# A change to a kernel

A Trainium2 kernel in Tile for eight cores. Each change is traced through the code before it is run; then its result is given, and at the end why.

## The inputs

From the reference program:

~~~python
D_MODEL = 1024
BATCH = 1
SEQ = 1024
DEPTH = 1
N_HEADS = 16
N_KV_GROUPS = 2
HEADS_PER_GROUP = N_HEADS // N_KV_GROUPS
HEAD_DIM = 64
NSA_WIDTH = N_HEADS * HEAD_DIM
KV_WIDTH = N_KV_GROUPS * HEAD_DIM
CMP_BLOCK = 32
CMP_STRIDE = 16
CMP_HIDDEN = 256
SEL_BLOCK = 64
N_SELECT = 8
WINDOW = 512
Q_BLOCK = 128
CONV_WIDTH = D_MODEL
CONV_KERNEL = 31
REL_BUCKETS = 32
REL_MAX_DIST = 128
EPS = 1e-6
MASK_VALUE = -1e30
FORCE_SCORE = 1e6
IN_WIDTH = NSA_WIDTH + 6 * KV_WIDTH + 3 * N_HEADS + NSA_WIDTH + 3 * CONV_WIDTH + 2 * D_MODEL
kernel_name = "hybrid_conformer_conv_nsa_gated_block"
_first_inputs = setup_float32
_narrow_inputs = setup_float32
~~~

The reference program's inputs, by name, type and shape, before any split over the cores:

~~~text
x: bfloat16 [1, 1024, 1024]
norm_in_g: bfloat16 [1, 1024]
w_in: bfloat16 [1, 1024, 7984]
pos_ck: bfloat16 [1, 32, 64]
w_ck1: bfloat16 [1, 2048, 256]
w_ck2: bfloat16 [1, 256, 64]
pos_cv: bfloat16 [1, 32, 64]
w_cv1: bfloat16 [1, 2048, 256]
w_cv2: bfloat16 [1, 256, 64]
rel_bias: bfloat16 [32, 16]
conv_w: bfloat16 [1, 31, 1024]
conv_b: bfloat16 [1, 1024]
conv_ln_g: bfloat16 [1, 1024]
conv_ln_b: bfloat16 [1, 1024]
w_conv_proj: bfloat16 [1, 1024, 1024]
w_nsa_proj: bfloat16 [1, 1024, 1024]
w_out: bfloat16 [1, 1024, 1024]
norm_f_g: bfloat16 [1024]
~~~

## The kernel

This version passes the check below. Parts that the changes do not touch are left out, as marked.

~~~python
import numpy as np
import concourse.bass as bass
import concourse.tile as tile
from concourse import mybir
F32 = mybir.dt.float32
F16 = mybir.dt.float16
BF = mybir.dt.bfloat16
ALU = mybir.AluOpType
ACTF = mybir.ActivationFunctionType
AX = mybir.AxisListType
ALL = ("core_a", "core_b", "hbm")
GROUPS = [list(range(8))]
BIG = 60000.0
def input_shard_spec():
    return {
        "conv_w": (None, None, ALL),
        "conv_b": (None, ALL),
        "rel_bias": (None, ALL),
    }
def _bucket(rel):
    rel = np.asarray(rel)
    r = np.maximum(rel, 0)
    relf = np.maximum(r, 1).astype(np.float32)
    large = 16 + (np.log(relf / np.float32(16)) / np.float32(np.log(128 / 16)) * np.float32(16)).astype(np.int32)
    large = np.minimum(large, 31)
    return np.where(r < 16, r, large)
def _consts():
# ... lines 28 to 49 left out
    c["ohc"] = ohc
    e = np.zeros((128, 128))
    for pp in range(128):
        e[pp, : 128 - pp] = -BIG
    c["edge"] = e
    kc = np.zeros((17, 1024))
    kc[0] = 1.0
    for j in range(16):
        kc[1 + j, 64 * j:64 * j + 64] = 256.0
    c["kconst"] = kc
    keep = np.zeros((128, 4, 16))
    add = np.zeros((128, 4, 16))
    for b in range(4):
        for p in range(128):
# ... lines 64 to 73 left out
def kernel(tc: tile.TileContext, ins: dict, outs: list) -> None:
    nc = tc.nc
    out = outs[0]
    C = _consts()
    import ml_dtypes
    d_eye = nc.inline_tensor(np.concatenate([C["idb"]], 1).astype(np.float32), name="d_eye")
    d_eyeb = nc.inline_tensor(C["idb"].astype(ml_dtypes.bfloat16), name="d_eyeb")
    d_f16 = nc.inline_tensor(np.concatenate([C["idb"], C["j256"], C["edge"]], 1).astype(np.float16), name="d_f16")
    d_oh = nc.inline_tensor(np.concatenate([C["oht"], C["ohc"]], 1).astype(ml_dtypes.bfloat16), name="d_oh")
    d_kc = nc.inline_tensor(C["kconst"].astype(np.float16), name="d_kc")
    d_ka = nc.inline_tensor(C["keepadd"].astype(np.float32), name="d_ka")
    d_vec = nc.dram_tensor("d_vec", [2, 384], F16, kind="Internal")
    pid = nc.sync.partition_id()
    pidv = nc.vector.partition_id()
    w_in = ins["w_in"]
    import contextlib
    with contextlib.ExitStack() as es:
        cp = es.enter_context(tc.sbuf_pool(name="cp", bufs=1))
        wk = es.enter_context(tc.sbuf_pool(name="wk", bufs=2))
# ... lines 93 to 95 left out
        def PB(name="pb"):
            return pbig.tile([128, 1024], F32, name=name, tag="pb")
        def PJ(name="pj"):
            return pj.tile([128, 512], F32, name=name, tag="pj")
        def TPb(dt):
            return ptp.tile([128, 4, 128], dt, name="tp", tag="pj")
        def PO():
            return po.tile([128, 256], F32, name="po", tag="pj")
        eye32 = cp.tile([128, 128], F32, name="eye32")
        eyeb = cp.tile([128, 128], BF, name="eyeb")
        cf16 = cp.tile([128, 384], F16, name="cf16")
        ohs = cp.tile([33, 896], BF, name="ohs")
        ka = cp.tile([128, 129], F32, name="ka")
        rb = cp.tile([33, 2], BF, name="rb")
        b31 = cp.tile([128, 2], BF, name="b31")
        stk = cp.tile([128, 128], BF, name="stk")
        xn = cp.tile([128, 8, 1024], BF, name="xn", tag="xn")
# ... lines 113 to 118 left out
        nc.gpsimd.dma_start(out=stk[8:16, :], in_=ins["conv_ln_g"][0].rearrange("(k p) -> k p", p=128))
        nc.gpsimd.dma_start(out=stk[16:24, :], in_=ins["conv_ln_b"][0].rearrange("(k p) -> k p", p=128))
        nc.gpsimd.dma_start(out=stk[24:55, :], in_=ins["conv_w"][0])
        nc.gpsimd.dma_start(out=stk[55:56, :], in_=ins["conv_b"][:, :])
        nc.gpsimd.dma_start(out=stk[56:72, :], in_=ins["pos_ck"][0].rearrange("(i two) d -> i (two d)", two=2))
        nc.gpsimd.dma_start(out=stk[72:88, :], in_=ins["pos_cv"][0].rearrange("(i two) d -> i (two d)", two=2))
        nc.gpsimd.dma_start(out=rb[0:32, :], in_=ins["rel_bias"][:, :])
        nc.gpsimd.dma_start(out=b31[:], in_=ins["rel_bias"][31:32, :].broadcast_to([128, 2]))
        nc.gpsimd.dma_start(out=ohs[:], in_=d_oh[:])
        nc.gpsimd.dma_start(out=eye32[:], in_=d_eye[:])
        nc.gpsimd.dma_start(out=cf16[:], in_=d_f16[:])
        nc.gpsimd.dma_start(out=ka[:], in_=d_ka[:])
        eyeh = cf16[:, 0:128]
        j256 = cf16[:, 128:256]
        edge = cf16[:, 256:384]
        W = cp.tile([128, 8, 1288], BF, name="W", tag="W")
        W48 = cp.tile([128, 8, 3, 16], BF, name="W48")
        wsrc = w_in[0].rearrange("(k p) n -> p k n", p=128)
        g64 = (pid // 4) * 64
        h128 = pid * 128
        def ldw(dst, off, n):
            nc.sync.dma_start(out=W[:, :, dst:dst + n], in_=wsrc[:, :, bass.ds(off, n)])
        wkv = cp.tile([128, 2, 16, 256], BF, name="wkv", tag="wkv")
        wc1 = wkv[:, 0]
        wv1 = wkv[:, 1]
        wc2 = cp.tile([128, 2, 64], BF, name="wc2")
        wv2 = cp.tile([128, 2, 64], BF, name="wv2")
# ... lines 146 to 148 left out
        nc.sync.dma_start(out=wc1, in_=ins["w_ck1"][0].rearrange("(i p) n -> p i n", p=128))
        nc.sync.dma_start(out=wv1, in_=ins["w_cv1"][0].rearrange("(i p) n -> p i n", p=128))
        nc.sync.dma_start(out=wc2[:], in_=ins["w_ck2"][0].rearrange("(i p) n -> p i n", p=128))
        nc.sync.dma_start(out=wv2[:], in_=ins["w_cv2"][0].rearrange("(i p) n -> p i n", p=128))
        ldw(256, g64 + 1280, 64)
        ldw(320, g64 + 1536, 64)
# ... lines 155 to 159 left out
        ss = cp.tile([128, 8], F32, name="ss")
        rstd = cp.tile([128, 8], F32, name="rstd")
        rsh = cp.tile([128, 8], F32, name="rsh")
        xT = cp.tile([128, 8, 1024], BF, name="xT", tag="xT")
        for b in range(8):
            sq = wk.tile([128, 1024], BF, name="sq", tag="sq")
# ... lines 166 to 173 left out
        mhalf = cp.tile([128, 128], F32, name="mhalf")
        nc.vector.memset(mhalf[:], -0.5)
        stT = cp.tile([128, 128], F32, name="stT")
        tp = TPb(BF)
        nc.tensor.transpose(tp[:, 0, :], stk[:], eyeb[:])
        nc.vector.tensor_copy(stT[:], tp[:, 0, :])
        posb = cp.tile([128, 32], BF, name="posb")
        nc.vector.tensor_copy(posb[:], stT[:, 56:88])
        gk = lambda k: stT[:, k:k + 1]
        tp = PJ()
        nc.tensor.matmul(tp[0:2, 0:384], rb[:], ohs[:, 0:384], start=True, stop=True)
        vecs = cp.tile([2, 384], F16, name="vecs")
        nc.vector.tensor_copy(vecs[:], tp[0:2, 0:384])
        nc.gpsimd.dma_start(out=d_vec[:], in_=vecs[:])
        T = cp.tile([128, 2, 256], F16, name="T")
        for h in range(2):
            nc.gpsimd.dma_start(out=T[:, h, :], in_=bass.AP(d_vec[:].tensor, h * 384, [[1, 128], [1, 256]]))
        Tc = cp.tile([128, 2, 128], F32, name="Tc")
        tcp = PO()
        tc3 = tcp[:, 0:256].rearrange("p (h m) -> p h m", h=2)
        rbb = lambda n: bass.AP(rb[:].tensor, rb[:].offset, [list(rb[:].ap[0]), [1, 2], [0, n]])
        oc = lambda rel0: ohs[:, 384 + rel0 + 160:384 + rel0 + 160 + 128]
        nc.tensor.matmul(tc3[:, :, 0:48], oc(160), rbb(48), start=True, stop=True)
        for m in range(-8, 7):
            nc.tensor.matmul(tc3[:, :, m + 56:m + 57], oc(-16 * m - 31), rbb(1), start=True, stop=True)
        nc.tensor.matmul(tc3[:, :, 63:128], oc(-143), rbb(65), start=True, stop=True)
        nc.vector.tensor_copy(Tc[:], tc3)
        nc.gpsimd.tensor_scalar(rstd[:], ss[:], 1.0 / 1024, 1e-6, ALU.mult, ALU.add)
        nc.gpsimd.tensor_tensor(rstd[:], rstd[:], mhalf[:, 0:8], ALU.pow)
        nc.vector.tensor_scalar(rsh[:], rstd[:], 0.5, None, ALU.mult)
        ones32 = cp.tile([128, 128], F32, name="ones32")
        nc.vector.memset(ones32[:], 1.0)
        rbp = PB()
        for b in range(8):
            dg = wk.tile([128, 128], F32, name="dg", tag="dg")
            nc.vector.tensor_scalar(dg[:], eye32[:], rstd[:, b:b + 1], None, ALU.mult)
            nc.tensor.matmul(rbp[:, b * 128:(b + 1) * 128], ones32[:], dg[:], start=True, stop=True)
        RB = cp.tile([128, 1024], F32, name="RB")
        nc.scalar.copy(RB[:], rbp[:])
        whi = cp.tile([128, 8, 256], BF, name="whi")
        wlo = cp.tile([128, 8, 192], BF, name="wlo")
        for k in range(8):
            nc.vector.tensor_scalar(whi[:, k, :], W[:, k, 0:256], gk(k), None, ALU.mult)
            nc.vector.scalar_tensor_tensor(wlo[:, k, :], W[:, k, 0:192], gk(k), whi[:, k, 0:192], ALU.mult, ALU.subtract)
        def scale_w(a, b):
            for k in range(8):
                nc.vector.tensor_scalar(W[:, k, a:b], W[:, k, a:b], gk(k), None, ALU.mult)
        H = lambda half: slice(half * 512, half * 512 + 512)
        def proj(col, n=128, w=W):
            ps = PB()
            for half in range(2):
                for k in range(8):
                    nc.tensor.matmul(ps[:, H(half)], w[:, k, col:col + n], xT[:, k, H(half)], start=(k == 0), stop=(k == 7))
            return ps
        ps = PB()
        for half in range(2):
# ... lines 230 to 234 left out
        t32 = wk.tile([128, 1024], F32, name="t32", tag="t32", bufs=1)
        nc.vector.tensor_tensor(t32[:], ps[:], RB[:], ALU.mult)
        khi = cp.tile([128, 1024], F16, name="khi")
        klo = cp.tile([128, 1024], F16, name="klo")
        vst = cp.tile([128, 1024], F16, name="vst")
        nc.vector.tensor_copy(khi[0:64, :], t32[0:64, :])
        nc.vector.tensor_tensor(klo[0:64, :], t32[0:64, :], khi[0:64, :], ALU.subtract)
        nc.vector.tensor_copy(khi[64:128, 0:1023], khi[0:64, 1:1024])
        nc.vector.tensor_copy(klo[64:128, 0:1023], klo[0:64, 1:1024])
        nc.scalar.copy(vst[0:64, :], t32[64:128, :])
        nc.scalar.copy(vst[64:128, 0:1023], t32[64:128, 1:1024])
        tap = lambda t, i: bass.AP(t[:].tensor, t[:].offset + 2 * i, [list(t[:].ap[0]), [16, 63]])
        pbias = PO()
        for kv, w1 in ((0, wc1), (1, wv1)):
            for ht in range(2):
# ... lines 250 to 252 left out
        pbs = cp.tile([128, 4], F32, name="pbs")
        nc.vector.tensor_copy(pbs[:], pbias[:, 0:4])
        kcm = cp.tile([128, 64], F32, name="kcm")
        vcm = cp.tile([128, 64], F16, name="vcm")
# ... lines 257 to 259 left out
        for kv in range(2):
            for ht in range(2):
# ... lines 262 to 270 left out
                z = wk.tile([128, 63], F32, name="z", tag="z")
                nc.vector.tensor_scalar(z[:], ph[:, 0:63], pbs[:, kv * 2 + ht:kv * 2 + ht + 1], None, ALU.add)
                th = wk.tile([128, 63], F32, name="th", tag="th")
                nc.scalar.activation(th[:], z[:], ACTF.Tanh, scale=0.5)
                s2 = wk.tile([128, 63], F32, name="s2", tag="s2")
                nc.vector.scalar_tensor_tensor(s2[:], th[:], 1.0, z[:], ALU.add, ALU.mult)
                hi = cp.tile([128, 63], F16, name=f"hh{kv}{ht}")
                nc.vector.tensor_copy(hi[:], s2[:])
                lo = None
                if kv == 0:
                    lo = cp.tile([128, 63], F16, name=f"hl{ht}")
                    nc.vector.tensor_tensor(lo[:], s2[:], hi[:], ALU.subtract)
                hid[kv, ht] = (hi, lo)
        wc2d = cp.tile([128, 2, 128], BF, name="wc2d")
# ... lines 285 to 301 left out
        ps = PB()
        for half in range(2):
            for k in range(8):
                nc.tensor.matmul(ps[:, H(half)], whi[:, k, 0:128], xT[:, k, H(half)], start=(k == 0), stop=False)
            for k in range(8):
                nc.tensor.matmul(ps[:, H(half)], wlo[:, k, 0:128], xT[:, k, H(half)], start=False, stop=(k == 7))
        q32 = cp.tile([128, 1024], F32, name="q32")
        nc.vector.scalar_tensor_tensor(q32[:], ps[:], 0.125, RB[:], ALU.mult, ALU.mult)
        qw = [cp.tile([96, 1024], F16, name=f"qw{h}") for h in range(2)]
        qs = [cp.tile([96, 1024], F16, name=f"qs{h}") for h in range(2)]
        for h in range(2):
            nc.scalar.copy(qw[h][0:64, :], q32[64 * h:64 * h + 64, :])
            nc.vector.tensor_copy(qs[h][0:64, :], qw[h][0:64, :])
        for h in range(2):
            bc = wk.tile([128, 32], F16, name="bc", tag="bc")
            nc.vector.memset(bc[:], 0.0)
            nc.vector.tensor_copy(bc[:, 0:1], b31[:, h:h + 1])
            tp = TPb(F16)
            nc.tensor.transpose(tp[0:32, 0, :], bc[:], eyeh)
            for b in range(8):
                nc.scalar.copy(qw[h][64:96, b * 128:(b + 1) * 128], tp[0:32, 0, :])
            nc.vector.tensor_copy(qs[h][64:96, 0:512], qw[h][64:96, 0:512])
        pnh = []
        imps = []
        oc_ps = None
        impf = cp.tile([128, 64], F32, name="impf")
        for h in range(2):
            L = PJ()
# ... lines 330 to 333 left out
            Ls = wk.tile([128, 8, 64], F32, name="Ls", tag="Ls")
            tcw = bass.AP(Tc[:].tensor, Tc[:].offset + h * 128, [list(Tc[:].ap[0]), [8, 8], [1, 64]])
            nc.vector.tensor_tensor(Ls[:], L[:].rearrange("p (s c) -> p s c", s=8), tcw, ALU.add)
            mx = wk.tile([128, 8], F32, name="mx", tag="mx")
# ... lines 338 to 341 left out
            sm = wk.tile([128, 8], F32, name="sm", tag="sm")
            s4 = wk.tile([128, 8, 16], F32, name="s4", tag="s4")
# ... lines 344 to 346 left out
            rc = wk.tile([128, 8], F32, name="rc", tag="rc")
# ... lines 348 to 350 left out
            im = impf if h == 0 else wk.tile([128, 64], F32, name="im1")
            imv = im[:].rearrange("p (s j) -> p s j", s=4)
            rc4 = rc[:, 0:4].unsqueeze(2).to_broadcast([128, 4, 16])
            qs_ = wk.tile([128, 4, 16], F32, name="qs_", tag="qs_")
# ... lines 355 to 361 left out
            pn = cp.tile([128, 8, 64], F16, name=f"pn{h}")
            nc.vector.tensor_tensor(pn[:], Ls[:], rc[:].unsqueeze(2).to_broadcast([128, 8, 64]), ALU.mult)
            pnh.append(pn)
        impe = cp.tile([128, 8, 64], F32, name="impe")
# ... lines 366 to 369 left out
        scale_w(384, 512)
        wkk = cp.tile([128, 8, 128], F16, name="wkk")
        for k in range(8):
            nc.vector.tensor_scalar(wkk[:, k, :], W[:, k, 256:384], gk(k), None, ALU.mult)
        for k in range(8):
            nc.vector.tensor_scalar(W[:, k, 512:518].rearrange("p (a b) -> p a b", a=3), W48[:, k, :, bass.ds(pidv * 2, 2)], gk(k), None, ALU.mult)
        ksel = cp.tile([81, 1024], F16, name="ksel")
        kwin = cp.tile([65, 1024], F16, name="kwin")
        nc.gpsimd.dma_start(out=ksel[64:81, :], in_=d_kc[:])
        nc.gpsimd.dma_start(out=kwin[64:65, :], in_=d_kc[0:1, :])
        ps = proj(0, w=wkk)
        nc.vector.tensor_tensor(ksel[0:64, :], ps[0:64, :], RB[0:64, :], ALU.mult)
        nc.vector.tensor_tensor(kwin[0:64, :], ps[64:128, :], RB[64:128, :], ALU.mult)
        V = cp.tile([128, 8, 128], F16, name="V")
        G = cp.tile([128, 8, 6], F32, name="G")
        for b in range(8):
            pt = PO()
            for k in range(8):
                nc.tensor.matmul(pt[:, 0:134], xT[:, k, b * 128:(b + 1) * 128], W[:, k, 384:518], start=(k == 0), stop=(k == 7))
            nc.scalar.mul(V[:, b, :], pt[:, 0:128], rstd[:, b:b + 1])
            nc.scalar.activation(G[:, b, :], pt[:, 128:134], ACTF.Tanh, scale=rsh[:, b:b + 1])
        nc.vector.tensor_scalar(G[:], G[:], 0.5, 0.5, ALU.mult, ALU.add)
        O = cp.tile([128, 8, 128], F32, name="O")
        for h in range(2):
            tp = TPb(F16)
            for i in range(4):
                nc.tensor.transpose(tp[:, i, :], pnh[h][:, 2 * i:2 * i + 2, :].rearrange("p s c -> p (s c)"), eyeh)
            pT = wk.tile([128, 4, 128], F16, name="pT", tag="pTc")
            nc.vector.tensor_copy(pT[:], tp[:, 0:4, :])
            for s in range(8):
                r0 = 64 * (s % 2)
                qb = 7 - s
                po_ = PO()
                nc.tensor.matmul(po_[:, 0:64], pT[r0:r0 + 64, s // 2, :], vcm[r0:r0 + 64, :], start=True, stop=True)
                nc.vector.tensor_scalar(O[:, qb, h * 64:(h + 1) * 64], po_[:, 0:64], G[:, qb, h:h + 1], None, ALU.mult)
        scale_w(520, 1288)
        def r4(ap):
            return ap.rearrange("p (s t) -> p s t", s=4)
        def evac(col, half, nm):
            ps = PJ()
            for k in range(8):
                nc.tensor.matmul(ps[:], W[:, k, col:col + 128], xT[:, k, H(half)], start=(k == 0), stop=(k == 7))
            t = wk.tile([128, 512], F16, name=nm, tag="ev", bufs=4)
            nc.vector.tensor_tensor(t[:], ps[:], RB[:, H(half)], ALU.mult)
            return t
        u = cp.tile([128, 1056], F16, name="u")
        nc.vector.memset(u[:, 0:32], 0.0)
        send1 = cp.tile([128, 8, 2, 128], F16, name="send1")
        recv1 = cp.tile([128, 8, 2, 128], F16, name="recv1")
        sendg = cp.tile([128, 8, 2, 128], F16, name="sendg")
        recvg = cp.tile([128, 8, 2, 128], F16, name="recvg")
        zs = cp.tile([128, 1024], F16, name="zs")
        def f_glu(half):
            av = evac(648, half, "av")
            bv = evac(776, half, "bv")
            nc.scalar.activation(bv[:], bv[:], ACTF.Tanh, scale=0.5)
            nc.vector.scalar_tensor_tensor(u[:, 32 + half * 512:544 + half * 512], bv[:], 1.0, av[:], ALU.add, ALU.mult)
        def f_silu(col, half, dst):
            zv = evac(col, half, "zv")
            zt = wk.tile([128, 512], F16, name="zt", tag="zt")
            nc.scalar.activation(zt[:], zv[:], ACTF.Tanh, scale=0.5)
            nc.vector.scalar_tensor_tensor(dst, r4(zt[:]), 1.0, r4(zv[:]), ALU.add, ALU.mult)
        def f_gate(j, half):
            mv = evac(1032 + 128 * j, half, "mv")
            nc.scalar.activation(sendg[:, half * 4:half * 4 + 4, j, :], r4(mv[:]), ACTF.Tanh, scale=0.5)
        def f_conv(half):
            pc = PJ()
            for t in range(31):
                nc.tensor.matmul(pc[:], dgs[:, t, :], u[:, half * 512 + t + 2:half * 512 + t + 2 + 512], start=(t == 0), stop=(t == 30))
            nc.scalar.activation(send1[:, half * 4:half * 4 + 4, 0, :], r4(pc[:]), ACTF.Identity, bias=stT[:, 55:56], scale=0.5)
        def a2a(dst, src, stream):
            f = "p r a t -> p r (a t)" if len(dst.shape) == 4 else "p r t -> p r t"
            d_, s_ = (dst[:].rearrange(f), src[:].rearrange(f)) if len(dst.shape) == 4 else (dst[:], src[:])
            with tc.collective(replica_groups=GROUPS, shared_outs=[dst[:]], sems=1, stream=stream) as cc:
                (recv,) = cc.sems
                inc = cc.remote_dma_broadcast_einops(d_, s_, remote_sem=recv, rearrange="R p S f -> S p R f")
                cc.wait_inc(recv, inc, acquire=[dst[:]])
        dgs = cp.tile([128, 31, 128], F16, name="dgs")
        for t in range(31):
            nc.gpsimd.tensor_scalar(dgs[:, t, :], eyeh, stT[:, 24 + t:25 + t], None, ALU.mult)
        evc = [0]
        def attend(br, h, qb, qt, kt, K, voff, k0):
            nk = (qb + 1 - k0)
            L = PB("L")
            q_ = qt[0:K, qb * 128:(qb + 1) * 128]
            n = nk * 128
            near0 = max(0, n - 256)
            toff = 256 - (n - near0)
            for c0 in range(0, n, 512):
                c1 = min(n, c0 + 512)
                extra = []
                a, b = max(c0, near0), c1
                if a < b:
                    extra.append((a, b, j256, T[:, h, toff + a - near0:toff + b - near0]))
                if br == 2 and qb >= 4 and c0 == 0:
                    extra.append((0, 128, j256, edge))
                nc.tensor.matmul(L[:, c0:c1], q_, kt[0:K, k0 * 128 + c0:k0 * 128 + c1], start=True, stop=not extra)
                for i, (a, b, l, r) in enumerate(extra):
                    nc.tensor.matmul(L[:, a:b], l, r, start=False, stop=(i == len(extra) - 1))
            nm = wk.tile([128, 1], F32, name="nm", tag="nm", bufs=6)
            nc.vector.tensor_reduce(nm[:], L[:, 0:n], AX.X, ALU.max, negate=True)
            P = wk.tile([128, 1024], F16, name="P", tag="P")
            sm = wk.tile([128, 1], F32, name="smm", tag="smm", bufs=6)
            nc.scalar.activation(P[:, 0:n], L[:, 0:n], ACTF.Exp, bias=nm[:], accum_out=sm[:])
            o_ = PO()
            for g in range(0, nk, 4):
                m = min(4, nk - g)
                tp = TPb(F16)
                for i in range(m):
                    nc.tensor.transpose(tp[:, i, :], P[:, (g + i) * 128:(g + i + 1) * 128], eyeh)
                PT = wk.tile([128, 4, 128], F16, name="PT", tag="PT", bufs=4)
                evc[0] += 1
                if evc[0] % 2 == 0:
                    nc.scalar.copy(PT[:, 0:m, :], tp[:, 0:m, :])
                else:
                    nc.vector.tensor_copy(PT[:, 0:m, :], tp[:, 0:m, :])
                for i in range(m):
                    j = g + i
                    nc.tensor.matmul(o_[:, 0:64], PT[:, i, :], V[:, k0 + j, voff:voff + 64], start=(j == 0), stop=(j == nk - 1))
            cf = wk.tile([128, 1], F32, name="cf", tag="cf", bufs=6)
            nc.vector.reciprocal(cf[:], sm[:])
            nc.vector.tensor_tensor(cf[:], cf[:], G[:, qb, br * 2 + h:br * 2 + h + 1], ALU.mult)
            ov = O[:, qb, h * 64:(h + 1) * 64]
            nc.vector.scalar_tensor_tensor(ov, o_[:, 0:64], cf[:], ov, ALU.mult, ALU.add)
        def win(qb):
            for h in range(2):
                attend(2, h, qb, qw[h], kwin, 65, 64, max(0, qb - 4))
        def sel(qb):
            for h in range(2):
                attend(1, h, qb, qs[h], ksel, 81, 0, 0)
# ... lines 500 to 511 left out
        ims = wk.tile([128, 4, 16], F32, name="ims")
# ... lines 513 to 515 left out
        for b in (3, 2, 1, 0):
            qb = 4 + b
            s = 3 - b
            pr = wk.tile([128, 16], F32, name="pr", tag="pr")
            nc.vector.tensor_tensor(pr[:], ims[:, s, :], ka[:, b * 16:(b + 1) * 16], ALU.mult)
            nc.vector.tensor_tensor(pr[:], pr[:], ka[:, 64 + b * 16:64 + (b + 1) * 16], ALU.add)
            m8 = wk.tile([128, 8], F32, name="m8", tag="m8")
            nc.vector.max(m8[:], pr[:])
            rp = wk.tile([128, 16], F32, name="rp", tag="rp")
            nc.vector.match_replace(rp[:], m8[:], pr[:], -3e6)
            pen = wk.tile([128, 2, 32], F16, name="pen", tag="pen")
            nc.vector.memset(pen[:], 0.0)
            nc.vector.tensor_tensor(rp[:], rp[:], pr[:], ALU.is_equal)
            tp = TPb(F16)
            for h in range(2):
                nc.vector.tensor_copy(pen[:, h, 0:1], b31[:, h:h + 1])
                nc.vector.tensor_scalar(pen[:, h, 1:17], rp[:], -BIG, None, ALU.mult)
                nc.tensor.transpose(tp[0:32, h, :], pen[:, h, :], eyeh)
                nc.scalar.copy(qs[h][64:96, qb * 128:(qb + 1) * 128], tp[0:32, h, :])
# ... lines 535 to 539 left out
        f_gate(1, 1)
        a2a(recvg, sendg, "a2ag")
        sel(5)
        f_silu(520, 0, r4(zs[:, 0:512]))
        f_silu(520, 1, r4(zs[:, 512:1024]))
        wcp = cp.tile([128, 8, 1024], BF, name="wcp", tag="xn")
        wo = cp.tile([128, 8, 1024], BF, name="wo", tag="wkv")
        wnp = cp.tile([128, 8, 1024], BF, name="wnp", tag="W")
        nc.sync.dma_start(out=wcp[:], in_=ins["w_conv_proj"][0].rearrange("(k p) n -> p k n", p=128))
        nc.sync.dma_start(out=wo[:], in_=ins["w_out"][0].rearrange("(k p) n -> p k n", p=128))
        xres = cp.tile([128, 1024], BF, name="xres")
        nc.sync.dma_start(out=xres[:], in_=ins["x"][0, bass.ds(h128, 128), :])
        gf = cp.tile([128, 1024], BF, name="gf")
        nc.sync.dma_start(out=gf[:], in_=ins["norm_f_g"][:].unsqueeze(0).broadcast_to([128, 1024]))
        nc.sync.dma_start(out=wnp[:], in_=ins["w_nsa_proj"][0].rearrange("(k p) n -> p k n", p=128))
        onesh = cp.tile([128, 128], F16, name="onesh")
        nc.vector.memset(onesh[:], 1.0 / 1024)
        pm = PO()
        for k in range(8):
            nc.tensor.matmul(pm[:, 0:128], onesh[:], recv1[:, k, 0, :], start=(k == 0), stop=(k == 7))
        mean = wk.tile([128, 128], F32, name="mean", bufs=1)
        nc.scalar.copy(mean[:], pm[:, 0:128])
        cen = wk.tile([128, 8, 128], F16, name="cen", tag="cen", bufs=1)
        csq = wk.tile([128, 8, 128], F16, name="csq", tag="csq", bufs=1)
        pvr = PO()
        for q in range(4):
            sl = slice(2 * q, 2 * q + 2)
            nc.gpsimd.tensor_tensor(cen[:, sl, :], recv1[:, sl, 0, :], mean[:].unsqueeze(1).to_broadcast([128, 2, 128]), ALU.subtract)
            nc.gpsimd.tensor_tensor(csq[:, sl, :], cen[:, sl, :], cen[:, sl, :], ALU.mult)
        for k in range(8):
            nc.tensor.matmul(pvr[:, 0:128], onesh[:], csq[:, k, :], start=(k == 0), stop=(k == 7))
        crs = wk.tile([128, 128], F32, name="crs", bufs=1)
        nc.scalar.copy(crs[:], pvr[:, 0:128])
        nc.gpsimd.tensor_scalar(crs[:], crs[:], 1e-6, None, ALU.add)
        nc.gpsimd.tensor_tensor(crs[:], crs[:], mhalf[:], ALU.pow)
        lnb = wk.tile([128, 8], F32, name="lnb", bufs=1)
        lng = wk.tile([128, 8], F32, name="lng", bufs=1)
        nc.gpsimd.tensor_scalar(lng[:], stT[:, 8:16], 0.5, None, ALU.mult)
        nc.gpsimd.tensor_scalar(lnb[:], stT[:, 16:24], 0.5, None, ALU.mult)
        ct = csq
        cw = wk.tile([128, 8, 128], BF, name="cw", bufs=1)
        for k in range(8):
            nc.gpsimd.tensor_tensor(cen[:, k, :], cen[:, k, :], crs[:], ALU.mult)
            nc.scalar.activation(ct[:, k, :], cen[:, k, :], ACTF.Tanh, scale=lng[:, k:k + 1], bias=lnb[:, k:k + 1])
            nc.vector.tensor_scalar(cen[:, k, :], cen[:, k, :], stT[:, 8 + k:9 + k], stT[:, 16 + k:17 + k], ALU.mult, ALU.add)
            nc.vector.scalar_tensor_tensor(ct[:, k, :], ct[:, k, :], 1.0, cen[:, k, :], ALU.add, ALU.mult)
            nc.vector.tensor_tensor(cw[:, k, :], ct[:, k, :], recv1[:, k, 1, :], ALU.mult)
        sel(4)
        m1 = wk.tile([128, 8, 128], F32, name="m1", tag="t32", bufs=1)
        for jh in range(2):
            yc = PJ()
            for j in range(4):
                for k in range(8):
                    nc.tensor.matmul(yc[:, j * 128:(j + 1) * 128], wcp[:, k, (jh * 4 + j) * 128:(jh * 4 + j + 1) * 128], cw[:, k, :], start=(k == 0), stop=(k == 7))
            nc.vector.scalar_tensor_tensor(m1[:, jh * 4:jh * 4 + 4, :], recvg[:, jh * 4:jh * 4 + 4, 0, :], 1.0, r4(yc[:]), ALU.add, ALU.mult)
        for qb in (2, 1, 0):
            win(qb)
        for qb in (3, 2, 1, 0):
            sel(qb)
        send2 = cp.tile([128, 8, 128], F16, name="send2")
        recv2 = cp.tile([128, 8, 128], F16, name="recv2")
        for qb in range(7, -1, -1):
            ob = wk.tile([128, 128], F16, name="ob", tag="ob")
            nc.scalar.copy(ob[:], O[:, qb, :])
            tp = TPb(F16)
            nc.tensor.transpose(tp[:, 0, :], ob[:], eyeh)
            nc.vector.tensor_tensor(send2[:, qb, :], tp[:, 0, :], zs[:, qb * 128:(qb + 1) * 128], ALU.mult)
        a2a(recv2, send2, "a2a2")
        mg = wk.tile([128, 8, 128], BF, name="mg", tag="csq", bufs=1)
        pf = PB()
        for jh in range(2):
            yn = PJ()
# ... lines 612 to 615 left out
            m2 = wk.tile([128, 4, 128], F32, name="m2", tag="m2")
            nc.vector.scalar_tensor_tensor(m2[:], recvg[:, js, 1, :], 1.0, r4(yn[:]), ALU.add, ALU.mult)
            nc.vector.scalar_tensor_tensor(mg[:, js, :], m1[:, js, :], 0.5, m2[:], ALU.mult, ALU.add)
        for half in range(2):
            for k in range(8):
                nc.tensor.matmul(pf[:, H(half)], mg[:, k, :], wo[:, k, H(half)], start=(k == 0), stop=(k == 7))
        y = wk.tile([128, 1024], F32, name="y", tag="t32", bufs=1)
        ysq = wk.tile([128, 1024], BF, name="ysq", tag="sq")
        fs = wk.tile([128, 4], F32, name="fs", bufs=1)
        for half in range(2):
            nc.vector.scalar_tensor_tensor(y[:, H(half)], pf[:, H(half)], 0.25, xres[:, H(half)], ALU.mult, ALU.add)
            nc.scalar.activation(ysq[:, H(half)], y[:, H(half)], ACTF.Square, accum_out=fs[:, half:half + 1])
        nc.gpsimd.tensor_tensor(fs[:, 2:3], fs[:, 0:1], fs[:, 1:2], ALU.add)
        nc.gpsimd.tensor_scalar(fs[:, 2:3], fs[:, 2:3], 1.0 / 1024, 1e-6, ALU.mult, ALU.add)
        nc.gpsimd.tensor_tensor(fs[:, 2:3], fs[:, 2:3], mhalf[:, 0:1], ALU.pow)
        yo = wk.tile([128, 1024], BF, name="yo", tag="sq")
        every = cp.tile([128, 8, 1024], BF, name="every", tag="xT")
        nc.vector.scalar_tensor_tensor(yo[:], y[:], fs[:, 2:3], gf[:], ALU.mult, ALU.mult)
        with tc.collective(replica_groups=GROUPS, shared_outs=[every[:]], sems=1, stream="fin") as cc:
            (recv,) = cc.sems
            inc = cc.remote_dma_broadcast_einops(every[:], yo[:], remote_sem=recv, repeat="R p f -> S p R f")
            cc.wait_inc(recv, inc, acquire=[every[:]])
        nc.sync.dma_start(out=out[0].rearrange("(r p) f -> p r f", p=128), in_=every[:])
~~~

## The check

Each version is built for the chip and then run in the instruction-level simulator with its race detector on. The run must end, and the outputs must be finite and agree with the reference within bounds. A version can fail by a data race, a semaphore race, a deadlock, NaN or inf, wrong values, a read of memory that it has not written, or a refusal by the build. The simulator fills memory that was never written with NaN and refuses most reads of bytes that still belong to an earlier tile. Tile gives a tile its slot at its first write; tiles of one tag take their slots in the order in which the code first writes them, while other ready work may be reordered; a deadlock over slots is found when the kernel is built.

## Change 1, to the kernel above

~~~diff
--- before.py
+++ after.py
@@ -52,10 +52,10 @@
     for pp in range(128):
         e[pp, : 128 - pp] = -BIG
     c["edge"] = e
-    kc = np.zeros((17, 1024))
+    kc = np.zeros((64, 1024))
     kc[0] = 1.0
     for j in range(16):
-        kc[1 + j, 64 * j:64 * j + 64] = 256.0
+        kc[32 + j, 64 * j:64 * j + 64] = 256.0
     c["kconst"] = kc
     keep = np.zeros((128, 4, 16))
     add = np.zeros((128, 4, 16))
@@ -124,10 +124,8 @@
         nc.gpsimd.dma_start(out=stk[72:88, :], in_=ins["pos_cv"][0].rearrange("(i two) d -> i (two d)", two=2))
         nc.gpsimd.dma_start(out=rb[0:32, :], in_=ins["rel_bias"][:, :])
         nc.gpsimd.dma_start(out=b31[:], in_=ins["rel_bias"][31:32, :].broadcast_to([128, 2]))
-        nc.gpsimd.dma_start(out=ohs[:], in_=d_oh[:])
-        nc.gpsimd.dma_start(out=eye32[:], in_=d_eye[:])
-        nc.gpsimd.dma_start(out=cf16[:], in_=d_f16[:])
-        nc.gpsimd.dma_start(out=ka[:], in_=d_ka[:])
+        nc.sync.dma_start(out=eye32[:], in_=d_eye[:])
+        nc.scalar.dma_start(out=cf16[:], in_=d_f16[:])
         eyeh = cf16[:, 0:128]
         j256 = cf16[:, 128:256]
         edge = cf16[:, 256:384]
@@ -146,6 +144,8 @@
         ldw(128, g64 + 1024, 64)
         ldw(192, g64 + 1152, 64)
         ldw(0, h128, 128)
+        nc.scalar.dma_start(out=ohs[:], in_=d_oh[:])
+        nc.scalar.dma_start(out=ka[:], in_=d_ka[:])
         nc.sync.dma_start(out=wc1, in_=ins["w_ck1"][0].rearrange("(i p) n -> p i n", p=128))
         nc.sync.dma_start(out=wv1, in_=ins["w_cv1"][0].rearrange("(i p) n -> p i n", p=128))
         nc.sync.dma_start(out=wc2[:], in_=ins["w_ck2"][0].rearrange("(i p) n -> p i n", p=128))
@@ -180,24 +180,6 @@
         posb = cp.tile([128, 32], BF, name="posb")
         nc.vector.tensor_copy(posb[:], stT[:, 56:88])
         gk = lambda k: stT[:, k:k + 1]
-        tp = PJ()
-        nc.tensor.matmul(tp[0:2, 0:384], rb[:], ohs[:, 0:384], start=True, stop=True)
-        vecs = cp.tile([2, 384], F16, name="vecs")
-        nc.vector.tensor_copy(vecs[:], tp[0:2, 0:384])
-        nc.gpsimd.dma_start(out=d_vec[:], in_=vecs[:])
-        T = cp.tile([128, 2, 256], F16, name="T")
-        for h in range(2):
-            nc.gpsimd.dma_start(out=T[:, h, :], in_=bass.AP(d_vec[:].tensor, h * 384, [[1, 128], [1, 256]]))
-        Tc = cp.tile([128, 2, 128], F32, name="Tc")
-        tcp = PO()
-        tc3 = tcp[:, 0:256].rearrange("p (h m) -> p h m", h=2)
-        rbb = lambda n: bass.AP(rb[:].tensor, rb[:].offset, [list(rb[:].ap[0]), [1, 2], [0, n]])
-        oc = lambda rel0: ohs[:, 384 + rel0 + 160:384 + rel0 + 160 + 128]
-        nc.tensor.matmul(tc3[:, :, 0:48], oc(160), rbb(48), start=True, stop=True)
-        for m in range(-8, 7):
-            nc.tensor.matmul(tc3[:, :, m + 56:m + 57], oc(-16 * m - 31), rbb(1), start=True, stop=True)
-        nc.tensor.matmul(tc3[:, :, 63:128], oc(-143), rbb(65), start=True, stop=True)
-        nc.vector.tensor_copy(Tc[:], tc3)
         nc.gpsimd.tensor_scalar(rstd[:], ss[:], 1.0 / 1024, 1e-6, ALU.mult, ALU.add)
         nc.gpsimd.tensor_tensor(rstd[:], rstd[:], mhalf[:, 0:8], ALU.pow)
         nc.vector.tensor_scalar(rsh[:], rstd[:], 0.5, None, ALU.mult)
@@ -215,9 +197,6 @@
         for k in range(8):
             nc.vector.tensor_scalar(whi[:, k, :], W[:, k, 0:256], gk(k), None, ALU.mult)
             nc.vector.scalar_tensor_tensor(wlo[:, k, :], W[:, k, 0:192], gk(k), whi[:, k, 0:192], ALU.mult, ALU.subtract)
-        def scale_w(a, b):
-            for k in range(8):
-                nc.vector.tensor_scalar(W[:, k, a:b], W[:, k, a:b], gk(k), None, ALU.mult)
         H = lambda half: slice(half * 512, half * 512 + 512)
         def proj(col, n=128, w=W):
             ps = PB()
@@ -243,6 +222,27 @@
         nc.vector.tensor_copy(klo[64:128, 0:1023], klo[0:64, 1:1024])
         nc.scalar.copy(vst[0:64, :], t32[64:128, :])
         nc.scalar.copy(vst[64:128, 0:1023], t32[64:128, 1:1024])
+        tp = PJ()
+        nc.tensor.matmul(tp[0:2, 0:384], rb[:], ohs[:, 0:384], start=True, stop=True)
+        vecs = cp.tile([2, 384], F16, name="vecs")
+        nc.vector.tensor_copy(vecs[:], tp[0:2, 0:384])
+        nc.gpsimd.dma_start(out=d_vec[:], in_=vecs[:])
+        T = cp.tile([128, 2, 256], F16, name="T")
+        for h in range(2):
+            nc.gpsimd.dma_start(out=T[:, h, :], in_=bass.AP(d_vec[:].tensor, h * 384, [[1, 128], [1, 256]]))
+        Tc = cp.tile([128, 2, 128], F32, name="Tc")
+        tcp = PO()
+        tc3 = tcp[:, 0:256].rearrange("p (h m) -> p h m", h=2)
+        rbb = lambda n: bass.AP(rb[:].tensor, rb[:].offset, [list(rb[:].ap[0]), [1, 2], [0, n]])
+        oc = lambda rel0: ohs[:, 384 + rel0 + 160:384 + rel0 + 160 + 128]
+        nc.tensor.matmul(tc3[:, :, 0:48], oc(160), rbb(48), start=True, stop=True)
+        for m in range(-8, 7):
+            nc.tensor.matmul(tc3[:, :, m + 56:m + 57], oc(-16 * m - 31), rbb(1), start=True, stop=True)
+        nc.tensor.matmul(tc3[:, :, 63:128], oc(-143), rbb(65), start=True, stop=True)
+        nc.vector.tensor_copy(Tc[:], tc3)
+        xS = cp.tile([128, 8, 1024], F16, name="xS", tag="xn")
+        for k in range(8):
+            nc.vector.scalar_tensor_tensor(xS[:, k, :], xT[:, k, :], gk(k), RB[:], ALU.mult, ALU.mult)
         tap = lambda t, i: bass.AP(t[:].tensor, t[:].offset + 2 * i, [list(t[:].ap[0]), [16, 63]])
         pbias = PO()
         for kv, w1 in ((0, wc1), (1, wv1)):
@@ -307,20 +307,15 @@
                 nc.tensor.matmul(ps[:, H(half)], wlo[:, k, 0:128], xT[:, k, H(half)], start=False, stop=(k == 7))
         q32 = cp.tile([128, 1024], F32, name="q32")
         nc.vector.scalar_tensor_tensor(q32[:], ps[:], 0.125, RB[:], ALU.mult, ALU.mult)
-        qw = [cp.tile([96, 1024], F16, name=f"qw{h}") for h in range(2)]
-        qs = [cp.tile([96, 1024], F16, name=f"qs{h}") for h in range(2)]
+        qw = [cp.tile([128, 1024], F16, name=f"qw{h}") for h in range(2)]
+        b31f = cp.tile([128, 2], F32, name="b31f")
+        nc.vector.tensor_copy(b31f[:], b31[:])
+        zc1 = cp.tile([128, 1], F32, name="zc1")
+        nc.gpsimd.memset(zc1[:], 0.0)
         for h in range(2):
+            nc.gpsimd.memset(qw[h][96:128, 0:512], 0.0)
+            nc.gpsimd.tensor_scalar(qw[h][64:96, :], zc1[64:96, :].to_broadcast([32, 1024]), b31f[64:96, h:h + 1], None, ALU.add)
             nc.scalar.copy(qw[h][0:64, :], q32[64 * h:64 * h + 64, :])
-            nc.vector.tensor_copy(qs[h][0:64, :], qw[h][0:64, :])
-        for h in range(2):
-            bc = wk.tile([128, 32], F16, name="bc", tag="bc")
-            nc.vector.memset(bc[:], 0.0)
-            nc.vector.tensor_copy(bc[:, 0:1], b31[:, h:h + 1])
-            tp = TPb(F16)
-            nc.tensor.transpose(tp[0:32, 0, :], bc[:], eyeh)
-            for b in range(8):
-                nc.scalar.copy(qw[h][64:96, b * 128:(b + 1) * 128], tp[0:32, 0, :])
-            nc.vector.tensor_copy(qs[h][64:96, 0:512], qw[h][64:96, 0:512])
         pnh = []
         imps = []
         oc_ps = None
@@ -367,27 +362,25 @@
             (recv,) = cc.sems
             inc = cc.remote_dma_broadcast_einops(impe[:], impf[:], remote_sem=recv, repeat="R p f -> S p R f")
             cc.wait_inc(recv, inc, acquire=[impe[:]])
-        scale_w(384, 512)
-        wkk = cp.tile([128, 8, 128], F16, name="wkk")
-        for k in range(8):
-            nc.vector.tensor_scalar(wkk[:, k, :], W[:, k, 256:384], gk(k), None, ALU.mult)
-        for k in range(8):
-            nc.vector.tensor_scalar(W[:, k, 512:518].rearrange("p (a b) -> p a b", a=3), W48[:, k, :, bass.ds(pidv * 2, 2)], gk(k), None, ALU.mult)
-        ksel = cp.tile([81, 1024], F16, name="ksel")
+        nc.vector.tensor_copy(W[:, :, 512:518].rearrange("p k (a b) -> p k a b", a=3), W48[:, :, :, bass.ds(pidv * 2, 2)])
+        ksel = cp.tile([128, 1024], F16, name="ksel")
         kwin = cp.tile([65, 1024], F16, name="kwin")
-        nc.gpsimd.dma_start(out=ksel[64:81, :], in_=d_kc[:])
+        nc.gpsimd.dma_start(out=ksel[64:128, :], in_=d_kc[:])
         nc.gpsimd.dma_start(out=kwin[64:65, :], in_=d_kc[0:1, :])
-        ps = proj(0, w=wkk)
-        nc.vector.tensor_tensor(ksel[0:64, :], ps[0:64, :], RB[0:64, :], ALU.mult)
-        nc.vector.tensor_tensor(kwin[0:64, :], ps[64:128, :], RB[64:128, :], ALU.mult)
+        ps = PB()
+        for half in range(2):
+            for k in range(8):
+                nc.tensor.matmul(ps[:, H(half)], W[:, k, 256:384], xS[:, k, H(half)], start=(k == 0), stop=(k == 7))
+        nc.scalar.copy(kwin[0:64, :], ps[64:128, :])
+        nc.vector.tensor_copy(ksel[0:64, :], ps[0:64, :])
         V = cp.tile([128, 8, 128], F16, name="V")
         G = cp.tile([128, 8, 6], F32, name="G")
         for b in range(8):
             pt = PO()
             for k in range(8):
-                nc.tensor.matmul(pt[:, 0:134], xT[:, k, b * 128:(b + 1) * 128], W[:, k, 384:518], start=(k == 0), stop=(k == 7))
-            nc.scalar.mul(V[:, b, :], pt[:, 0:128], rstd[:, b:b + 1])
-            nc.scalar.activation(G[:, b, :], pt[:, 128:134], ACTF.Tanh, scale=rsh[:, b:b + 1])
+                nc.tensor.matmul(pt[:, 0:134], xS[:, k, b * 128:(b + 1) * 128], W[:, k, 384:518], start=(k == 0), stop=(k == 7))
+            nc.scalar.copy(V[:, b, :], pt[:, 0:128])
+            nc.scalar.activation(G[:, 7 - b, :], pt[:, 128:134], ACTF.Tanh, scale=0.5)
         nc.vector.tensor_scalar(G[:], G[:], 0.5, 0.5, ALU.mult, ALU.add)
         O = cp.tile([128, 8, 128], F32, name="O")
         for h in range(2):
@@ -396,22 +389,19 @@
                 nc.tensor.transpose(tp[:, i, :], pnh[h][:, 2 * i:2 * i + 2, :].rearrange("p s c -> p (s c)"), eyeh)
             pT = wk.tile([128, 4, 128], F16, name="pT", tag="pTc")
             nc.vector.tensor_copy(pT[:], tp[:, 0:4, :])
+            po_ = PJ()
             for s in range(8):
                 r0 = 64 * (s % 2)
-                qb = 7 - s
-                po_ = PO()
-                nc.tensor.matmul(po_[:, 0:64], pT[r0:r0 + 64, s // 2, :], vcm[r0:r0 + 64, :], start=True, stop=True)
-                nc.vector.tensor_scalar(O[:, qb, h * 64:(h + 1) * 64], po_[:, 0:64], G[:, qb, h:h + 1], None, ALU.mult)
-        scale_w(520, 1288)
+                nc.tensor.matmul(po_[:, s * 64:(s + 1) * 64], pT[r0:r0 + 64, s // 2, :], vcm[r0:r0 + 64, :], start=True, stop=True)
+            nc.vector.tensor_tensor(O[:, :, h * 64:(h + 1) * 64], po_[:].rearrange("p (s d) -> p s d", s=8),
+                                    G[:, :, h:h + 1].to_broadcast([128, 8, 64]), ALU.mult)
         def r4(ap):
             return ap.rearrange("p (s t) -> p s t", s=4)
-        def evac(col, half, nm):
+        def projh(col, half):
             ps = PJ()
             for k in range(8):
-                nc.tensor.matmul(ps[:], W[:, k, col:col + 128], xT[:, k, H(half)], start=(k == 0), stop=(k == 7))
-            t = wk.tile([128, 512], F16, name=nm, tag="ev", bufs=4)
-            nc.vector.tensor_tensor(t[:], ps[:], RB[:, H(half)], ALU.mult)
-            return t
+                nc.tensor.matmul(ps[:], W[:, k, col:col + 128], xS[:, k, H(half)], start=(k == 0), stop=(k == 7))
+            return ps
         u = cp.tile([128, 1056], F16, name="u")
         nc.vector.memset(u[:, 0:32], 0.0)
         send1 = cp.tile([128, 8, 2, 128], F16, name="send1")
@@ -420,18 +410,19 @@
         recvg = cp.tile([128, 8, 2, 128], F16, name="recvg")
         zs = cp.tile([128, 1024], F16, name="zs")
         def f_glu(half):
-            av = evac(648, half, "av")
-            bv = evac(776, half, "bv")
-            nc.scalar.activation(bv[:], bv[:], ACTF.Tanh, scale=0.5)
-            nc.vector.scalar_tensor_tensor(u[:, 32 + half * 512:544 + half * 512], bv[:], 1.0, av[:], ALU.add, ALU.mult)
+            pb_ = projh(776, half)
+            bv = wk.tile([128, 512], F16, name="bv", tag="ev", bufs=3)
+            nc.scalar.activation(bv[:], pb_[:], ACTF.Tanh, scale=0.5)
+            pa = projh(648, half)
+            nc.vector.scalar_tensor_tensor(u[:, 32 + half * 512:544 + half * 512], bv[:], 1.0, pa[:], ALU.add, ALU.mult)
         def f_silu(col, half, dst):
-            zv = evac(col, half, "zv")
-            zt = wk.tile([128, 512], F16, name="zt", tag="zt")
-            nc.scalar.activation(zt[:], zv[:], ACTF.Tanh, scale=0.5)
-            nc.vector.scalar_tensor_tensor(dst, r4(zt[:]), 1.0, r4(zv[:]), ALU.add, ALU.mult)
+            pz = projh(col, half)
+            zt = wk.tile([128, 512], F16, name="zt", tag="ev", bufs=3)
+            nc.scalar.activation(zt[:], pz[:], ACTF.Tanh, scale=0.5)
+            nc.vector.scalar_tensor_tensor(dst, r4(zt[:]), 1.0, r4(pz[:]), ALU.add, ALU.mult)
         def f_gate(j, half):
-            mv = evac(1032 + 128 * j, half, "mv")
-            nc.scalar.activation(sendg[:, half * 4:half * 4 + 4, j, :], r4(mv[:]), ACTF.Tanh, scale=0.5)
+            pg = projh(1032 + 128 * j, half)
+            nc.scalar.activation(sendg[:, half * 4:half * 4 + 4, j, :], r4(pg[:]), ACTF.Tanh, scale=0.5)
         def f_conv(half):
             pc = PJ()
             for t in range(31):
@@ -488,15 +479,15 @@
                     nc.tensor.matmul(o_[:, 0:64], PT[:, i, :], V[:, k0 + j, voff:voff + 64], start=(j == 0), stop=(j == nk - 1))
             cf = wk.tile([128, 1], F32, name="cf", tag="cf", bufs=6)
             nc.vector.reciprocal(cf[:], sm[:])
-            nc.vector.tensor_tensor(cf[:], cf[:], G[:, qb, br * 2 + h:br * 2 + h + 1], ALU.mult)
-            ov = O[:, qb, h * 64:(h + 1) * 64]
+            nc.vector.tensor_tensor(cf[:], cf[:], G[:, 7 - qb, br * 2 + h:br * 2 + h + 1], ALU.mult)
+            ov = O[:, 7 - qb, h * 64:(h + 1) * 64]
             nc.vector.scalar_tensor_tensor(ov, o_[:, 0:64], cf[:], ov, ALU.mult, ALU.add)
         def win(qb):
             for h in range(2):
                 attend(2, h, qb, qw[h], kwin, 65, 64, max(0, qb - 4))
         def sel(qb):
             for h in range(2):
-                attend(1, h, qb, qs[h], ksel, 81, 0, 0)
+                attend(1, h, qb, qw[h], ksel, 112, 0, 0)
         f_glu(0)
         win(7)
         f_glu(1)
@@ -523,15 +514,14 @@
             nc.vector.max(m8[:], pr[:])
             rp = wk.tile([128, 16], F32, name="rp", tag="rp")
             nc.vector.match_replace(rp[:], m8[:], pr[:], -3e6)
-            pen = wk.tile([128, 2, 32], F16, name="pen", tag="pen")
+            pen = wk.tile([128, 32], F16, name="pen", tag="pen")
             nc.vector.memset(pen[:], 0.0)
             nc.vector.tensor_tensor(rp[:], rp[:], pr[:], ALU.is_equal)
+            nc.vector.tensor_scalar(pen[:, 0:16], rp[:], -BIG, None, ALU.mult)
             tp = TPb(F16)
+            nc.tensor.transpose(tp[0:32, 0, :], pen[:], eyeh)
             for h in range(2):
-                nc.vector.tensor_copy(pen[:, h, 0:1], b31[:, h:h + 1])
-                nc.vector.tensor_scalar(pen[:, h, 1:17], rp[:], -BIG, None, ALU.mult)
-                nc.tensor.transpose(tp[0:32, h, :], pen[:, h, :], eyeh)
-                nc.scalar.copy(qs[h][64:96, qb * 128:(qb + 1) * 128], tp[0:32, h, :])
+                nc.scalar.copy(qw[h][96:128, qb * 128:(qb + 1) * 128], tp[0:32, 0, :])
         sel(7)
         f_gate(0, 0)
         sel(6)
@@ -542,8 +532,8 @@
         sel(5)
         f_silu(520, 0, r4(zs[:, 0:512]))
         f_silu(520, 1, r4(zs[:, 512:1024]))
-        wcp = cp.tile([128, 8, 1024], BF, name="wcp", tag="xn")
-        wo = cp.tile([128, 8, 1024], BF, name="wo", tag="wkv")
+        wcp = cp.tile([128, 8, 1024], BF, name="wcp", tag="wkv")
+        wo = cp.tile([128, 8, 1024], BF, name="wo", tag="xT")
         wnp = cp.tile([128, 8, 1024], BF, name="wnp", tag="W")
         nc.sync.dma_start(out=wcp[:], in_=ins["w_conv_proj"][0].rearrange("(k p) n -> p k n", p=128))
         nc.sync.dma_start(out=wo[:], in_=ins["w_out"][0].rearrange("(k p) n -> p k n", p=128))
@@ -562,10 +552,8 @@
         cen = wk.tile([128, 8, 128], F16, name="cen", tag="cen", bufs=1)
         csq = wk.tile([128, 8, 128], F16, name="csq", tag="csq", bufs=1)
         pvr = PO()
-        for q in range(4):
-            sl = slice(2 * q, 2 * q + 2)
-            nc.gpsimd.tensor_tensor(cen[:, sl, :], recv1[:, sl, 0, :], mean[:].unsqueeze(1).to_broadcast([128, 2, 128]), ALU.subtract)
-            nc.gpsimd.tensor_tensor(csq[:, sl, :], cen[:, sl, :], cen[:, sl, :], ALU.mult)
+        nc.vector.tensor_tensor(cen[:], recv1[:, :, 0, :], mean[:].unsqueeze(1).to_broadcast([128, 8, 128]), ALU.subtract)
+        nc.scalar.activation(csq[:], cen[:], ACTF.Square)
         for k in range(8):
             nc.tensor.matmul(pvr[:, 0:128], onesh[:], csq[:, k, :], start=(k == 0), stop=(k == 7))
         crs = wk.tile([128, 128], F32, name="crs", bufs=1)
@@ -578,12 +566,12 @@
         nc.gpsimd.tensor_scalar(lnb[:], stT[:, 16:24], 0.5, None, ALU.mult)
         ct = csq
         cw = wk.tile([128, 8, 128], BF, name="cw", bufs=1)
+        nc.vector.tensor_tensor(cen[:], cen[:], crs[:].unsqueeze(1).to_broadcast([128, 8, 128]), ALU.mult)
         for k in range(8):
-            nc.gpsimd.tensor_tensor(cen[:, k, :], cen[:, k, :], crs[:], ALU.mult)
             nc.scalar.activation(ct[:, k, :], cen[:, k, :], ACTF.Tanh, scale=lng[:, k:k + 1], bias=lnb[:, k:k + 1])
             nc.vector.tensor_scalar(cen[:, k, :], cen[:, k, :], stT[:, 8 + k:9 + k], stT[:, 16 + k:17 + k], ALU.mult, ALU.add)
-            nc.vector.scalar_tensor_tensor(ct[:, k, :], ct[:, k, :], 1.0, cen[:, k, :], ALU.add, ALU.mult)
-            nc.vector.tensor_tensor(cw[:, k, :], ct[:, k, :], recv1[:, k, 1, :], ALU.mult)
+        nc.vector.scalar_tensor_tensor(ct[:], ct[:], 1.0, cen[:], ALU.add, ALU.mult)
+        nc.vector.tensor_tensor(cw[:], ct[:], recv1[:, :, 1, :], ALU.mult)
         sel(4)
         m1 = wk.tile([128, 8, 128], F32, name="m1", tag="t32", bufs=1)
         for jh in range(2):
@@ -600,7 +588,7 @@
         recv2 = cp.tile([128, 8, 128], F16, name="recv2")
         for qb in range(7, -1, -1):
             ob = wk.tile([128, 128], F16, name="ob", tag="ob")
-            nc.scalar.copy(ob[:], O[:, qb, :])
+            nc.scalar.copy(ob[:], O[:, 7 - qb, :])
             tp = TPb(F16)
             nc.tensor.transpose(tp[:, 0, :], ob[:], eyeh)
             nc.vector.tensor_tensor(send2[:, qb, :], tp[:, 0, :], zs[:, qb * 128:(qb + 1) * 128], ALU.mult)
@@ -629,7 +617,7 @@
         nc.gpsimd.tensor_scalar(fs[:, 2:3], fs[:, 2:3], 1.0 / 1024, 1e-6, ALU.mult, ALU.add)
         nc.gpsimd.tensor_tensor(fs[:, 2:3], fs[:, 2:3], mhalf[:, 0:1], ALU.pow)
         yo = wk.tile([128, 1024], BF, name="yo", tag="sq")
-        every = cp.tile([128, 8, 1024], BF, name="every", tag="xT")
+        every = cp.tile([128, 8, 1024], BF, name="every", tag="xn")
         nc.vector.scalar_tensor_tensor(yo[:], y[:], fs[:, 2:3], gf[:], ALU.mult, ALU.mult)
         with tc.collective(replica_groups=GROUPS, shared_outs=[every[:]], sems=1, stream="fin") as cc:
             (recv,) = cc.sems
~~~

### Trace

1. Hunks in order.
 - `kc` becomes 64 rows, with its block indicators in rows 32..47.
 - The `eye32`, `cf16`, `ohs` and `ka` loads move to the sync and scalar queues.
 - The `T`/`Tc` block moves below the `vst` copies, and `scale_w` goes.
 - `xS` (F16, tag `xn`) is added.
 - `qw` gets 128 partitions; `qs` and `bc` go; `b31f` and `zc1` appear.
 - `wkk` goes; projections read raw `W` with `xS`; `ksel` has 128 rows.
 - `G` and `O` are indexed by `7 - qb`.
 - The eight compressed outputs share one `PJ` bank.
 - `evac` becomes `projh`, and tag `ev` has 3 buffers.
 - `sel` uses K = 112, and `pen` is `[128, 32]`.
 - Tags: `wcp` to `wkv`, `wo` to `xT`, `every` to `xn`.
 - The layer-norm work moves from GpSimd to Vector and Scalar.

2. Do the moved loads cast? `d_eye` is float32 into F32, `d_f16` float16 into F16, `d_oh` bfloat16 into BF, `d_ka` float32 into F32. None casts, so a hardware queue may issue them. `ohs` is filled before `rb[:], ohs[:, 0:384]` reads it, and Tile supplies that wait. Closed.

3. Does anything printed read `T` or `Tc` in the stretch the block jumped over? Between the old and new places stand `rstd`, `RB`, `whi`/`wlo`, the `ps` projection and the `khi`/`klo`/`vst` copies. None does. Lines 230 to 234 are left out. The write of `d_vec` and the two reads of it keep their order.

4. `xS[:, k, :] = xT * gk(k) * RB`. `xT`, `stT` and `RB` are all written above it. RB carries `rstd` of each token on every partition, so `W.T @ xS` equals the old scaled product. `V` therefore needs no `rstd`, and `G` needs `Tanh(0.5 x)`, as written. `xS` is F16 against BF weights; the former `wkk` (F16) against `xT` (BF) was also a 16-bit mixture. `W` columns 512:518 get six raw gate columns: destination `[128, 8, 3, 2]`, source `[128, 8, 3, 2]`. `W` is no longer multiplied by `g`, and no consumer printed below still expects it.

5. Slots. Tag `xn` holds `xn`, `xS`, `every`; `xT` holds `xT`, `wo`; `wkv` holds `wkv`, `wcp`. Each tile is 8·1024·2 = 16384 bytes per partition. `xS` waits for the last reader of `xn`, though lines 166 to 173 are left out. `xT` is last read by the q matmuls, so `wo` can enter. `every` waits for the final projection that reads `xS`, and the collective declares it in `shared_outs`. No cycle appears. Space shrinks with `qs` and `wkk` gone.

6. Selected attention. `ksel[64:128]` takes all 64 rows of `d_kc`: row 64 is ones, rows 65..95 zero, rows 96..111 are 256 on their own 64 keys. `qw[64:96]` is `b31f` in every row, so rows 65..95 contribute b31·0 and row 64 contributes b31 once. Columns 0:512 of rows 96..127 are zeroed. Columns 512:1024 come from `tp[0:32, 0, :]` for `qb` 7, 6, 5, 4, with 16 penalties and 16 zeros. K = 112 reads rows 0..111, all written. A blocked key gets −60000·256, as before. `win` reads rows 0..64. No unwritten byte is reached.

7. `zc1[64:96]`, `b31f[64:96]` and the output all start at partition 64, and GpSimd touches only SBUF here. The operands are legal.

8. Reversed indices. Slot `s` of `po_` belongs to `qb = 7 - s`. `G[:, 7 - b]` stores block b, `O[:, s]` takes `G[:, s, h]`, `attend` uses `7 - qb` for both, and the final loop copies `O[:, 7 - qb]`. For qb = 7, 4 and 0 the slots are 0, 3 and 7 throughout. Consistent.

9. The compressed outputs in one bank. Before, `po_ = PO()` stood inside the `s` loop, so every `s` had its own PSUM tile. Now `po_ = PJ()` stands outside: 512 fp32, exactly one 2 KiB bank. With `r0 = 64 * (s % 2)`:
 - s = 0 contracts partitions 0:64 into columns 0:64
 - s = 1 contracts 64:128 into columns 64:128
 - s = 6 is again rows 0:64, into 384:448
 - s = 7 is rows 64:128, into 448:512

 Does `start=True` hurt? It clears written bits and leaves data alone, and each group is a single matmul, so the numbers survive.

10. What orders s = 0 against s = 1? Both are TensorE instructions whose columns are disjoint, so only queue order stands between them. Their operands start at partitions 0 and 64, hence at different row tiles of the array. The Trainium skill's PSUM page states that different row tiles may not access one bank at the same time, that software must synchronise them, and that two such writes into one bank and quadrant raise a collision. The TensorE page's row-tiling part says matmuls on different row groups run concurrently, starting about 4 ns apart. Completion in program order does not stop the overlap. With M = 128, all four quadrants of the bank are shared.

11. Does a line force a gap? Both matmuls read one `pT`, written by a single `tensor_copy`, and one `vcm`; the evacuation follows the whole loop. Nothing waits between s = 0 and s = 1, and the pattern repeats seven times per head, for two heads. The removed per-`s` tiles were what separated the banks.

12. Remaining places. `f_glu` reads `pb_` by Scalar, then `pa` as the only PSUM input of its Vector instruction; `f_silu` likewise. `bv` and `zt` rotate over three slots in code order. In the layer norm, `cen` is written whole before `Square`, `pvr` reads `csq` before `ct` overwrites it, and the whole-tile `ct` and `cw` products follow all eight slices. All closed.

13. Weighing: indices, values, slots and first writes close on printed lines. The alternating row tiles in the shared `po_` bank remain open on every schedule, since these adjacent matmuls have no wait between them. The doubt is whether the detector models conflicts within TensorE; if it does not, the computed values come out right. The forecast is a PSUM bank conflict in the compressed-output loop.

Verdict before the run: it fails with a data race (chance of passing: 40 in 100).

### Result

The version failed with a data race.

~~~text
concourse.bass_interp.WorkerRaceCondition: Worker process crashed during simulation: 1 (exit code 1), 2 (exit code 1), 3 (exit code 1), 4 (exit code 1), 5 (exit code 1), 6 (exit code 1), 7 (exit code 1), 8 (exit code 1)
Worker 1 raised bass_rust.PsumBankConflict: PSUM bank conflict (core 0): PE WRITE(pj_888) and the earlier PE WRITE(pj_888) both use PSUM bank 6, partitions 0-31, and nothing orders them: the earlier instruction is PE instruction #844 and engine PE is only synchronized with PE instructions through #836. PSUM collision: two Tensor Engine matmuls from different row tiles (stationary operands at SBUF partitions 0 and 64, tiling mode 64x128) write the same PSUM bank quadrant (partitions 0-127 and 0-127) without ordering. The PE array runs different row tiles of one tiling mode concurrently; on trn2 [cut]
Prior Instruction I-889 :  PE Matmult out=[dt.float32@pj_888_set:[[512, 128], [1, 64]]] in=[dt.float16@vcm_489_set:[[64, 64], [1, 64]], dt.float16@pT_886_set:[[512, 64], [1, 128]]] start_tensor_calc=True stop_tensor_calc=True tile_size=(64, 128) tile_position=(0, 0) ldweights=False  layer=timed_kernel
Current Instruction I-890 :  PE Matmult out=[dt.float32@pj_888_set+64:[[512, 128], [1, 64]]] in=[dt.float16@vcm_489_set+4096:[[64, 64], [1, 64]], dt.float16@pT_886_set+32768:[[512, 64], [1, 128]]] start_tensor_calc=True stop_tensor_calc=True tile_size=(64, 128) tile_position=(64, 0) ldweights=False  layer=timed_kernel
Prior Instruction Traceback:
File "kernel.py", line 395, in kernel
nc.tensor.matmul(po_[:, s * 64:(s + 1) * 64], pT[r0:r0 + 64, s // 2, :], vcm[r0:r0 + 64, :], start=True, stop=True)
~~~

## Trying a fix

Steps 9 to 11 found it: pj_888 is the shared `po_` in bank 6, I-889 is s = 0 at row tile 0, and I-890 is s = 1 at row tile 64, column 64. Here each row tile gets its own PSUM tile; evacuating between the parities keeps one live.

~~~diff
--- before.py
+++ after.py
@@ -390,10 +390,13 @@
             pT = wk.tile([128, 4, 128], F16, name="pT", tag="pTc")
             nc.vector.tensor_copy(pT[:], tp[:, 0:4, :])
-            po_ = PJ()
-            for s in range(8):
-                r0 = 64 * (s % 2)
-                nc.tensor.matmul(po_[:, s * 64:(s + 1) * 64], pT[r0:r0 + 64, s // 2, :], vcm[r0:r0 + 64, :], start=True, stop=True)
-            nc.vector.tensor_tensor(O[:, :, h * 64:(h + 1) * 64], po_[:].rearrange("p (s d) -> p s d", s=8),
-                                    G[:, :, h:h + 1].to_broadcast([128, 8, 64]), ALU.mult)
+            for e in range(2):
+                r0 = 64 * e
+                po_ = PO()
+                for i in range(4):
+                    nc.tensor.matmul(po_[:, i * 64:(i + 1) * 64], pT[r0:r0 + 64, i, :], vcm[r0:r0 + 64, :], start=True, stop=True)
+                Oe = O[:].rearrange("p (a b) d -> p a b d", b=2)[:, :, e, h * 64:(h + 1) * 64]
+                Ge = G[:].rearrange("p (a b) c -> p a b c", b=2)[:, :, e, h:h + 1]
+                nc.vector.tensor_tensor(Oe, po_[:].rearrange("p (s d) -> p s d", s=4),
+                                        Ge.to_broadcast([128, 4, 64]), ALU.mult)
         def r4(ap):
             return ap.rearrange("p (s t) -> p s t", s=4)
~~~

Each `PO()` tile now receives four matmuls from one row tile, filling 4 · 64 = 256 columns. Slot 2i + e still pairs with `pT` index i. If both parities reuse one bank, the second waits for the first evacuation, so no second live tile is required and no slot cycle appears. The new risk is the strided views of `O` and `G`; the larger one is a fault in later code that the first stop hid. A pass is likely. Chance of passing: 83 in 100.

The patched version passed the check.

The run confirms that giving each row tile its own PSUM tile clears the conflict, and that the strided views of `O` and `G` build and give right values; the patched version was not run on a chip. This cures the fault. It gives up the single PSUM tile and single evacuation per head for two of each. "keeps one live" is too strong: evacuating between the parities lets one buffer suffice, but with more both may be live. No other printed loop alternates row tiles.

## Why change 1 failed

The rule comes from the Trainium skill's PSUM page: different row tiles may not access one bank at the same time, and software must order them. Queue order is not enough, and disjoint columns do not help. Before the change, a fresh `po_ = PO()` for every `s` kept neighbouring matmuls out of one live bank.

A chip would be harmed too: that page reports error 1004 for such writes at four or more fp32 columns per matmul, and these write 64. This kernel on a chip: not run.

The trace in hindsight. Steps 9 to 11 decided it. The result settles step 13's doubt whether the detector models conflicts within TensorE; it does.

Step 9's "the numbers survive" holds only for the bit clearing that it tests; it does not cover a chip's collision.

The recount agrees elsewhere: 8 × 64 = 512 fp32 fills 2 KiB, seven alternations per head, K = 112 covers rows 0 to 111, and slots 0, 3 and 7 serve `qb` 7, 4 and 0.

Steps 3 and 5 rested partly on left-out lines, so step 13's "close on printed lines" says too much about the slots. The patched version changes only this loop against the failing one, so the other hunks got through the same check together; none was tested alone.

To carry over. When several small matmuls are gathered into one PSUM tile, check the start partition of each stationary operand: matmuls from different row tiles of one tiling mode with nothing ordering them may not share a bank and quadrant, even at disjoint columns.
